# A change to a kernel

A Trainium2 kernel in Tile for eight cores. Each change is traced through the code before it is run; then its result is given, and at the end why.

## The inputs

From the reference program:

~~~python
D_MODEL = 1024
BATCH = 1
SEQ = 2048
DEPTH = 1
EXPAND = 2
D_INNER = EXPAND * D_MODEL
D_SB = D_INNER // 2
D_SSD = D_INNER - D_SB
SB_HEAD_DIM = 64
SB_HEADS = D_SB // SB_HEAD_DIM
SB_BLOCK = 128
SSD_HEAD_DIM = 64
SSD_HEADS = D_SSD // SSD_HEAD_DIM
SSD_GROUPS = 2
SSD_STATE = 128
SSD_CHUNK = 128
CONV_W = 4
CONV_DIM = D_SSD + 2 * SSD_GROUPS * SSD_STATE
D_IN_PROJ = 4 * D_SB + D_SSD + CONV_DIM + SSD_HEADS
EPS = 1e-6
kernel_name = "hymba_stickbreaking_ssd_layer"
_drawn_inputs = setup_float32
def setup_float32(seed: int = 0) -> dict:
    key = jax.random.key(0)
    ks = jax.random.split(key, 14)
    f32 = jnp.float32
    x = jax.random.normal(ks[0], (BATCH, SEQ, D_MODEL), f32)
    norm_w = 1.0 + 0.02 * jax.random.normal(ks[1], (DEPTH, D_MODEL), f32)
    w_in = jax.random.normal(ks[2], (DEPTH, D_MODEL, D_IN_PROJ), f32) * D_MODEL ** -0.5
    q_norm_w = 1.0 + 0.02 * jax.random.normal(ks[3], (DEPTH, SB_HEAD_DIM), f32)
    k_norm_w = 1.0 + 0.02 * jax.random.normal(ks[4], (DEPTH, SB_HEAD_DIM), f32)
    conv_w = jax.random.normal(ks[5], (DEPTH, CONV_W, CONV_DIM), f32) * CONV_W ** -0.5
    conv_b = 0.01 * jax.random.normal(ks[6], (DEPTH, CONV_DIM), f32)
    u = jax.random.uniform(ks[7], (DEPTH, SSD_HEADS), f32)
    dt0 = jnp.exp(u * (math.log(0.1) - math.log(0.001)) + math.log(0.001))
    dt_bias = dt0 + jnp.log(-jnp.expm1(-dt0))
    A_log = jnp.log(jax.random.uniform(ks[8], (DEPTH, SSD_HEADS), f32, minval=1.0, maxval=16.0))
    D_skip = 1.0 + 0.02 * jax.random.normal(ks[9], (DEPTH, SSD_HEADS), f32)
    sb_norm_w = 1.0 + 0.02 * jax.random.normal(ks[10], (DEPTH, D_SB), f32)
    ssd_norm_w = 1.0 + 0.02 * jax.random.normal(ks[11], (DEPTH, D_SSD), f32)
    w_out = jax.random.normal(ks[12], (DEPTH, D_INNER, D_MODEL), f32) * D_INNER ** -0.5
    return {"x": x, "norm_w": norm_w, "w_in": w_in, "q_norm_w": q_norm_w,
            "k_norm_w": k_norm_w, "conv_w": conv_w, "conv_b": conv_b,
            "dt_bias": dt_bias, "A_log": A_log, "D_skip": D_skip,
            "sb_norm_w": sb_norm_w, "ssd_norm_w": ssd_norm_w, "w_out": w_out}
def setup_float32(seed=0):
    import zlib
    import numpy as np
    out = dict(_drawn_inputs(seed))
    spreads = {}
    factors = {'q_norm_w': 8.0,
     'k_norm_w': 8.0,
     'conv_b': 7.279,
     'D_skip': 7.032,
     'sb_norm_w': 5.843,
     'ssd_norm_w': 5.686}
    for name, (base, spread) in spreads.items():
        noise = np.random.default_rng([zlib.crc32(name.encode()), seed]).standard_normal(out[name].shape)
        drawn = base * np.exp(spread * noise) if base else spread * noise
        out[name] = __import__('jax').numpy.asarray(drawn.astype(out[name].dtype))
    for name, factor in factors.items():
        out[name] = (out[name] * factor).astype(out[name].dtype)
    return out
def setup_inputs():
    return {k: jnp.asarray(v).astype(jnp.bfloat16) for k, v in setup_float32(0).items()}
~~~

## The kernel

This version passes the check below.

~~~python
from concourse import bass, mybir
F32 = mybir.dt.float32
BF = mybir.dt.bfloat16
AF = mybir.ActivationFunctionType
ALU = mybir.AluOpType
AX = mybir.AxisListType
EPS = 1e-6
NEG = -29952.0
def input_shard_spec():
    return {}
def hi16(ap):
    names = " ".join("abcd"[i] for i in range(len(ap.shape) - 2))
    v = ap.bitcast(BF)
    return v.rearrange(f"p {names} (f two) -> p {names} f two", two=2)[..., 1]
def kernel(tc, ins, outs):
    nc = tc.nc
    x, w_in, w_out, out = ins["x"], ins["w_in"], ins["w_out"], outs[0]
    PS = bass.MemoryType.PSUM
    groups = [list(range(8))]
    pid = nc.sync.partition_id()
    pid_act = nc.scalar.partition_id()
    NoSync = mybir.DependencyInfo(mybir.DependencyClass.NoSync, mybir.DependencyReason.DATA)
    def after(inst, prev):
        tc.add_manual_dep(inst.ins, prev.ins.name, NoSync, reason="engine order")
    from itertools import cycle
    stream = cycle(range(4))
    from contextlib import ExitStack
    es = ExitStack()
    with es, nc.allow_non_contiguous_dma(reason="small parameter loads"):
        cst = es.enter_context(tc.tile_pool(name="cst", bufs=1))
        per = es.enter_context(tc.tile_pool(name="per", bufs=1))
        ps = es.enter_context(tc.tile_pool(name="ps", bufs=1, space=PS))
        spp = es.enter_context(tc.tile_pool(name="spp", bufs=1))
        lat = spp
        def k2(name, shape, dt=F32):
            return spp.tile(shape, dt, name=name, tag="k2", bufs=6)
        def mmt(name, dt=F32, tag="mm", bufs=2):
            return ps.tile([128, 512 if dt == F32 else 1024], dt, name=name, tag=tag, bufs=bufs)
        st = per.tile([128, 2, 2, 1024], BF, name="st", tag="st", bufs=1)
        xo = st[:, 0]
        nc.sync.dma_start(out=xo[:, 0, :], in_=x[0, bass.ds(pid * 128, 128), :])
        nc.scalar.dma_start(out=xo[:, 1, :], in_=x[0, bass.ds(pid_act * 128 + 1024, 128), :])
        ident = cst.tile([128, 128], BF, name="ident")
        nc.gpsimd.memset(ident[:], 0.0)
        nc.gpsimd.affine_select(out=ident[:], in_=ident[:], compare_op=ALU.not_equal, fill=1.0, base=0, pattern=[[-1, 128]], channel_multiplier=1)
        mhalf = cst.tile([128, 8], F32, name="mhalf")
        nc.vector.memset(mhalf[:], -0.5)
        nw = cst.tile([128, 8], BF, name="nw")
        nc.sync.dma_start(out=nw[:], in_=ins["norm_w"][0, :].rearrange("(k p) -> p k", p=128))
        W1 = per.tile([128, 8, 386], BF, name="W1", tag="W1", bufs=1)
        W2 = per.tile([128, 8, 256], BF, name="W2", tag="W2", bufs=1)
        W3 = per.tile([128, 8, 192], BF, name="W3", tag="W3", bufs=1)
        grp4 = pid // 4 * 4
        def wload(dst, off):
            n = dst.shape[2]
            return nc.sync.dma_start(out=dst, in_=w_in[0, :, bass.ds(off, n)].rearrange("(k p) c -> p k c", p=128))
        for s in range(3):
            wload(W1[:, :, s * 128:(s + 1) * 128], pid * 128 + s * 1024)
        wload(W1[:, :, 384:386], pid * 2 + 6656)
        qkw = cst.tile([128, 2], BF, name="qkw")
        hp = cst.tile([128, 3, 2], BF, name="hp")
        for i, nm in enumerate(("dt_bias", "A_log", "D_skip")):
            nc.sync.dma_start(out=hp[:, i, :], in_=ins[nm][0:1, bass.ds(pid * 2, 2)].to_broadcast([128, 2]))
        for h in range(2):
            nc.sync.dma_start(out=qkw[h * 64:h * 64 + 64, 0:1], in_=ins["q_norm_w"][0, :].rearrange("(p o) -> p o", o=1))
            nc.sync.dma_start(out=qkw[h * 64:h * 64 + 64, 1:2], in_=ins["k_norm_w"][0, :].rearrange("(p o) -> p o", o=1))
        cw = cst.tile([128, 2, 5], BF, name="cw")
        onw = cst.tile([128, 16], BF, name="onw")
        def rsq(dst, src, scale, n):
            a = nc.gpsimd.tensor_scalar(out=dst, in0=src, scalar1=scale, scalar2=EPS, op0=ALU.mult, op1=ALU.add)
            return a, nc.gpsimd.tensor_tensor(out=dst, in0=dst, in1=mhalf[:, 0:n], op=ALU.pow)
        def late_loads(behind):
            ld = []
            ld.append(wload(W3[:, :, 0:128], pid * 128 + 5120))
            ld.append(wload(W3[:, :, 128:160], pid * 32 + 6144))
            ld.append(wload(W3[:, :, 160:192], pid * 32 + 6400))
            for i, rows, off in ((0, slice(0, 128), pid * 128), (1, slice(0, 32), pid * 32 + 1024), (1, slice(32, 64), pid * 32 + 1280)):
                n = rows.stop - rows.start
                ld.append(nc.sync.dma_start(out=cw[rows, i, 0:4], in_=ins["conv_w"][0, :, bass.ds(off, n)].rearrange("w p -> p w")))
                ld.append(nc.sync.dma_start(out=cw[rows, i, 4:5], in_=ins["conv_b"][0, bass.ds(off, n)].rearrange("(p o) -> p o", o=1)))
            for s in range(2):
                ld.append(wload(W2[:, :, s * 128:(s + 1) * 128], pid * 128 + (3 + s) * 1024))
            ld.append(nc.sync.dma_start(out=onw[:, 0:8], in_=ins["sb_norm_w"][0, :].rearrange("(k p) -> p k", p=128)))
            ld.append(nc.sync.dma_start(out=onw[:, 8:16], in_=ins["ssd_norm_w"][0, :].rearrange("(k p) -> p k", p=128)))
            for i in ld:
                tc.add_manual_dep(i.ins, behind.ins.name, mybir.DependencyInfo(mybir.DependencyClass.Sync, mybir.DependencyReason.DATA), reason="behind the all-gather")
        hT = [per.tile([128, 8, 8, 128], BF, name=f"hT{p}", tag="big", bufs=2) for p in range(2)]
        hown = [st[:, 1, p, :].rearrange("p (k t) -> p k t", k=8) for p in range(2)]
        for p in range(2):
            ssx = cst.tile([128, 1], F32, name=f"ssx{p}")
            hn = k2("hn", [128, 1024], BF)
            nc.scalar.activation(hn[:], xo[:, p, :], AF.Square, accum_out=ssx[:])
            rx = cst.tile([128, 1], F32, name=f"rx{p}")
            a, b = rsq(rx[:], ssx[:], 1.0 / 1024, 1)
            if p == 1:
                after(a, pw)
            pw = b
            nc.vector.tensor_scalar(out=hn[:], in0=xo[:, p, :], scalar1=rx[:], scalar2=None, op0=ALU.mult)
            tpp = mmt("tpx", BF)
            for k in range(8):
                nc.tensor.transpose(tpp[:, k * 128:(k + 1) * 128], hn[:, k * 128:(k + 1) * 128], ident[:])
            hw = nc.vector.tensor_tensor(out=hown[p], in0=tpp[:].rearrange("p (k t) -> p k t", k=8),
                                         in1=nw[:].unsqueeze(2).to_broadcast([128, 8, 128]), op=ALU.mult)
            with tc.collective(replica_groups=groups, stream=next(stream), shared_outs=[hT[p][:]], sems=1) as cc:
                (rs,) = cc.sems
                inc = cc.remote_dma_broadcast_einops(hT[p][:].rearrange("p r k t -> p r (k t)"), st[:, 1, p, :], remote_sem=rs, repeat="R p f -> S p R f")
                cc.wait_inc(rs, inc, acquire=[hT[p][:]])
        def h_tile(T, k):
            return hT[T // 8][:, T % 8, k, :]
        late_loads(hw)
        ones = cst.tile([128, 128], BF, name="ones")
        nc.vector.memset(ones[:], 1.0)
        nones = cst.tile([128, 128], BF, name="nones")
        nc.vector.memset(nones[:], -1.0)
        ntri = cst.tile([128, 128], BF, name="ntri")
        after(nc.gpsimd.affine_select(out=ntri[:], in_=nones[:], compare_op=ALU.is_gt, fill=0.0, base=0, pattern=[[-1, 128]], channel_multiplier=1), pw)
        zero = cst.tile([128, 128], BF, name="zero")
        nc.vector.memset(zero[:], 0.0)
        sbmask = cst.tile([128, 128], BF, name="sbmask")
        after(nc.gpsimd.affine_select(out=sbmask[:], in_=zero[:], compare_op=ALU.is_gt, fill=NEG, base=0, pattern=[[1, 128]], channel_multiplier=-1), pw)
        sdmask = cst.tile([128, 128], BF, name="sdmask")
        after(nc.gpsimd.affine_select(out=sdmask[:], in_=zero[:], compare_op=ALU.is_ge, fill=NEG, base=0, pattern=[[1, 128]], channel_multiplier=-1), pw)
        onesf = cst.tile([128, 128], F32, name="onesf")
        nc.vector.memset(onesf[:], 1.0)
        triuf = cst.tile([128, 128], F32, name="triuf")
        after(nc.gpsimd.affine_select(out=triuf[:], in_=onesf[:], compare_op=ALU.is_ge, fill=0.0, base=0, pattern=[[1, 128]], channel_multiplier=-1), pw)
        triu = cst.tile([128, 128], BF, name="triu")
        nc.vector.tensor_copy(triu[:], triuf[:])
        qz = [per.tile([128, 2048], BF, name=f"qz{h}") for h in range(2)]
        for h in range(2):
            nc.vector.memset(qz[h][64 - 64 * h:128 - 64 * h, :], 0.0)
        kT = per.tile([128, 2048], BF, name="kT")
        v = per.tile([128, 16, 128], BF, name="v")
        dtr = per.tile([128, 16, 2], F32, name="dtr")
        wqk = cst.tile([128, 1], F32, name="wqk")
        nc.vector.tensor_scalar(out=wqk[:], in0=qkw[:, 0:1], scalar1=qkw[:, 1:2], scalar2=0.125, op0=ALU.mult, op1=ALU.mult)
        def proj_qkv(T):
            acc = mmt("pqkv")
            for k in range(8):
                nc.tensor.matmul(acc[:, 0:386], lhsT=h_tile(T, k), rhs=W1[:, k, :], start=(k == 0), stop=(k == 7))
            rs_ = k2("raw", [128, 2, 4, 64])
            raw, sq = rs_[:, 0], rs_[:, 1]
            rf = raw.rearrange("p a b -> p (a b)")
            nc.scalar.copy(rf, acc[:, 0:256])
            nc.scalar.copy(v[:, T, :], acc[:, 256:384])
            nc.vector.tensor_tensor(out=dtr[:, T, :], in0=acc[:, 384:386], in1=hp[:, 0, :], op=ALU.add)
            nc.scalar.activation(sq.rearrange("p a b -> p (a b)"), rf, AF.Square)
            ss = cst.tile([128, 4], F32, name="ssq", tag="ssq", bufs=4)
            red = nc.vector.tensor_reduce(ss[:], sq, axis=AX.X, op=ALU.add)
            rq = cst.tile([128, 4], F32, name="rq", tag="rq", bufs=4)
            rsq(rq[:], ss[:], 1.0 / 64, 4)
            def scaled(nxt=None):
                qn = spp.tile([128, 4, 64], BF, name="qn", tag="qn", bufs=4)
                i = nc.vector.tensor_tensor(out=qn[:], in0=raw, in1=rq[:].unsqueeze(2).to_broadcast([128, 4, 64]), op=ALU.mult)
                if nxt is not None:
                    after(i, nxt)
                return qn
            return scaled, red
        def turn_qk(T, qn):
            tq = mmt("tq", BF, tag="tp", bufs=1)
            qf = qn[:].rearrange("p a b -> p (a b)")
            nc.tensor.transpose(tq[:, 0:128], qf[:, 0:128], ident[:])
            nc.tensor.transpose(tq[:, 128:256], qf[:, 128:256], ident[:])
            sl = slice(T * 128, T * 128 + 128)
            for h in range(2):
                hs = slice(64 * h, 64 * h + 64)
                nc.vector.tensor_scalar(out=qz[h][hs, sl], in0=tq[hs, 0:128], scalar1=wqk[hs, :], scalar2=None, op0=ALU.mult)
            nc.scalar.copy(kT[:, sl], tq[:, 128:256])
        xbc_t = per.tile([128, 3, 2048], BF, name="xbc", tag="xbc", bufs=1)
        xbc = [xbc_t[:, i, :] for i in range(3)]
        cwf = cst.tile([128, 2, 5], F32, name="cwf")
        dgs = {}
        def late_constants(behind):
            for i, n in enumerate(NCH):
                after(nc.vector.tensor_copy(cwf[0:n, i, :], cw[0:n, i, :]), behind)
                dgs[i] = spp.tile([128, 4, 128], BF, name="dg", tag="dg", bufs=2)
                for t in range(4):
                    nc.vector.tensor_scalar(out=dgs[i][0:n, t, 0:n], in0=ident[0:n, 0:n], scalar1=cwf[0:n, i, t:t + 1], scalar2=None, op0=ALU.mult)
        U = {}
        NCH = (128, 64)
        conv_out = [xbc[0], None]
        def proj_xbc(i, q4):
            n = NCH[i]
            if q4 == 0:
                if i == 1:
                    conv_out[1] = e3a[0:64, 0, :]
            acc = mmt("pc")
            for k in range(8):
                nc.tensor.matmul(acc[0:n, :], lhsT=W3[:, k, i * 128:i * 128 + n], rhs=hT[q4 // 2][:, 4 * (q4 % 2):4 * (q4 % 2) + 4, k, :], start=(k == 0), stop=(k == 7))
            u = spp.tile([128, 516], BF, name="U", tag="U", bufs=3)
            if q4 == 0:
                nc.vector.memset(u[0:n, 0:3], 0.0)
            else:
                nc.vector.tensor_copy(u[0:n, 0:3], U[i, q4 - 1][0:n, 512:515])
            (nc.scalar.copy if i else nc.vector.tensor_copy)(u[0:n, 3:515], acc[0:n, :])
            U[i, q4] = u
        def conv(i, q4):
            n = NCH[i]
            cv = mmt("cv")
            for t in range(4):
                nc.tensor.matmul(cv[0:n, :], lhsT=dgs[i][0:n, t, 0:n], rhs=U[i, q4][0:n, t:t + 512], start=(t == 0), stop=(t == 3))
            co = conv_out[i][:, 512 * q4:512 * q4 + 512]
            if i:
                nc.scalar.activation(co, cv[0:n, :], AF.Identity, bias=cwf[0:n, i, 4:5])
            else:
                nc.vector.tensor_scalar(out=co, in0=cv[0:n, :], scalar1=cwf[0:n, i, 4:5], scalar2=None, op0=ALU.add)
            if (i, q4) == (1, 3):
                share_bc()
        bcd = nc.dram_tensor("bc_all", [512, 2048], BF)
        def share_bc():
            with tc.collective(replica_groups=groups, stream=next(stream), shared_outs=[bcd[:, :]], sems=1) as cc:
                (rs,) = cc.sems
                inc = cc.remote_dma_broadcast_einops(bcd[:, :], conv_out[1], remote_sem=rs, repeat="R p f -> S (R p) f")
                cc.wait_inc(rs, inc, acquire=[bcd[:, :]])
            bv = bcd[:, :].rearrange("(r k p) f -> r k p f", k=2, p=32)
            for k in range(2):
                for r in range(4):
                    nc.sync.dma_start(out=xbc[1 + k][32 * r:32 * r + 32, :], in_=bv[bass.ds(grp4 + r, 1), k, :, :].rearrange("o p f -> (o p) f"))
        zh = per.tile([128, 16, 256], BF, name="zh", tag="st", bufs=1)
        def proj_z(T):
            acc = mmt("pz")
            for k in range(8):
                nc.tensor.matmul(acc[:, 0:256], lhsT=h_tile(T, k), rhs=W2[:, k, :], start=(k == 0), stop=(k == 7))
            nc.vector.tensor_copy(zh[:, T, :], acc[:, 0:256])
        Et = {}
        e3a = per.tile([128, 6, 2048], BF, name="e3a", tag="e3", bufs=1)
        def alloc_e(Q):
            if Q == 0:
                e0 = per.tile([128, 2, 1280], BF, name="e0", tag="L1", bufs=1)
            elif Q == 2:
                e2 = per.tile([128, 4, 2048], BF, name="e2", tag="Eo", bufs=1)
            elif Q == 3:
                e3 = per.tile([128, 6, 2048], BF, name="e3", tag="e3", bufs=1)
            for J in range(Q + 1):
                for h in range(2):
                    if Q == 0:
                        Et[Q, J, h] = e0[:, h, :]
                    elif J == Q:
                        Et[Q, J, h] = per.tile([128, 1280], BF, name=f"E{Q}{J}{h}", tag="Ed", bufs=4)[:]
                    elif Q == 1:
                        Et[Q, J, h] = e3a[:, 2 + h, :]
                    elif Q == 3:
                        Et[Q, J, h] = e3[:, 2 * J + h, :]
                    else:
                        Et[Q, J, h] = e2[:, 2 * J + h, :]
        DOFF = [0, 512, 896, 1152]
        def evw(Q, J, h, b):
            if J == Q:
                return Et[Q, J, h][:, DOFF[b]:DOFF[b] + 512 - 128 * b], 128 * b
            return Et[Q, J, h][:, 512 * b:512 * b + 512], 0
        G = {}
        Yd = {}
        class Step:
            def __init__(self, u, Q, j1, h):
                self.u, self.Q, self.j1, self.h = u, Q, j1, h
                self.diag = j1 >= 4 * Q
                self.offs = [max(0, 128 * (j - 4 * Q)) for j in (j1, j1 - 1)]
            def first(self):
                S = spp.tile([128, 1024], F32, name="S", tag="S", bufs=4)
                self.z, self.S = [], []
                at = 0
                Q, h = self.Q, self.h
                for a in range(2):
                    j, off = self.j1 - a, self.offs[a]
                    n = 512 - off
                    z = mmt("z", tag=f"z{self.u % 2}", bufs=2)
                    nc.tensor.matmul(z[:, 0:n], lhsT=kT[:, j * 128:(j + 1) * 128], rhs=qz[h][:, Q * 512 + off:Q * 512 + 512], start=True, stop=True)
                    if self.diag:
                        nc.tensor.matmul(z[:, 0:128], lhsT=ident[:], rhs=sbmask[:], start=False, stop=True, skip_group_check=True)
                    nc.scalar.activation(S[:, at:at + n], z[:, 0:n], AF.Softplus)
                    self.z.append(z)
                    self.S.append(S[:, at:at + n])
                    at += n
                self.out = None
                self.Y = [None, self.S[0]]
                if self.diag:
                    last = self.j1 % 4 == 1
                    if last:
                        self.Y[0] = Yd[Q, h]
                        self.Y[1] = self.grow(Yd[Q, h], self.S[0])
                    if not last or Q > 0:
                        self.out = Yd[Q, h] = self.grow(self.Y[1], self.S[1])
                elif self.j1 > 1:
                    self.out = self.S
            def grow(self, Y, S):
                n = S.shape[1]
                Y2 = k2("Y", [128, 512])
                nc.gpsimd.tensor_copy(Y2[:, 0:128], S[:, 0:128])
                nc.gpsimd.tensor_tensor(out=Y2[:, 128:n], in0=Y, in1=S[:, 128:n], op=ALU.add)
                return Y2[:, 0:n]
            def second(self):
                for a in range(2):
                    z, S, Y = self.z[a], self.S[a], self.Y[a]
                    n = S.shape[1]
                    nc.tensor.matmul(z[:, 0:n], lhsT=ntri[:], rhs=hi16(S), start=False, stop=True, skip_group_check=True)
                    if Y is not None:
                        nc.tensor.matmul(z[:, n - Y.shape[1]:n], lhsT=nones[:], rhs=hi16(Y), start=False, stop=True, skip_group_check=True)
                    j = self.j1 - a
                    nc.vector.tensor_tensor(out=evw(self.Q, j // 4, self.h, j % 4)[0], in0=z[:, 0:n], in1=S, op=ALU.subtract)
        def carry(Q, J, Ys):
            cs = mmt("cs", tag="cs", bufs=1)
            for h in range(2):
                src = Ys[h] if isinstance(Ys[h], list) else [Ys[h]]
                for i in range(4):
                    for n, y in enumerate(src):
                        nc.tensor.matmul(cs[:, h * 4 + i:h * 4 + i + 1], lhsT=hi16(y[:, i * 128:(i + 1) * 128]), rhs=ones[:, 0:1], start=(n == 0), stop=(n == len(src) - 1))
            if J == 2 * Q:
                G[Q] = cst.tile([128, 6, 8], F32, name=f"R{Q}")
                nc.vector.tensor_copy(G[Q][:, J - 1, :], cs[:, 0:8])
            else:
                nc.vector.tensor_tensor(out=G[Q][:, J - 1, :], in0=cs[:, 0:8], in1=G[Q][:, J, :], op=ALU.add)
        def gates(Q):
            z4 = zh[:, 4 * Q:4 * Q + 4, :]
            nc.scalar.activation(z4, z4, AF.Silu)
        def silu_xbc(i, hf):
            xb = xbc[i][:, 1024 * hf:1024 * hf + 1024]
            nc.scalar.activation(xb, xb, AF.Silu)
        grecv = [[lat.tile([128, 8, 2, 64], BF, name=f"gr{i}{p}") for p in range(2)] for i in range(2)]
        PAIR = {0: (0, 0), 1: (0, 1), 2: (1, 0), 3: (1, 1)}
        def exchange(i, Q, gsend):
            p, q = PAIR[Q]
            dst = grecv[i][p][:, :, q, :]
            with tc.collective(replica_groups=groups, stream=next(stream), shared_outs=[dst], sems=1) as cc:
                (rs,) = cc.sems
                inc = cc.remote_dma_broadcast_einops(dst, gsend[:], remote_sem=rs, rearrange="R p S f -> S p R f")
                cc.wait_inc(rs, inc, acquire=[dst])
        def send4(i, g, Q, cp=nc.vector.tensor_copy):
            tp = mmt("tg", BF, tag="tp", bufs=1)
            for a in range(4):
                nc.tensor.transpose(tp[:, a * 128:(a + 1) * 128], g[:, a, :], ident[:])
            gsend = lat.tile([128, 8, 64], BF, name="gs", tag="gs", bufs=2)
            cp(gsend[:].rearrange("p a b -> p (a b)"), tp[:, 0:512])
            exchange(i, Q, gsend)
        oacc, Gq = {}, {}
        def exp_g(Q):
            if Q > 0:
                Gq[Q] = cst.tile([128, 6, 2, 4], F32, name=f"G{Q}")
                nc.scalar.activation(Gq[Q][:, 0:2 * Q].rearrange("p a b c -> p (a b c)"), G[Q][:, 0:2 * Q, :].rearrange("p a b -> p (a b)"), AF.Exp, scale=-1.0)
        def exp_e(Q, J, h):
            E = Et[Q, J, h]
            nc.scalar.activation(E, E, AF.Exp)
        def pv(Q, J, half):
            o = mmt("o")
            ov = o[:].rearrange("p (i h d) -> p i h d", i=4, h=2)
            for i in range(4):
                for h in range(2):
                    bs = [b for b in half if J < Q or b <= i]
                    for n, b in enumerate(bs):
                        e, off = evw(Q, J, h, b)
                        nc.tensor.matmul(ov[:, i, h, :], lhsT=e[:, i * 128 - off:i * 128 - off + 128], rhs=v[:, 4 * J + b, 64 * h:64 * h + 64],
                                         start=(n == 0), stop=(n == len(bs) - 1))
            if J == Q:
                oacc[Q] = lat.tile([128, 4, 2, 64], F32, name="oacc", tag="oacc", bufs=3)
                nc.vector.tensor_copy(oacc[Q][:], ov)
            else:
                acc = oacc[Q]
                tmp = k2("otmp", [128, 4, 2, 64])
                gb = Gq[Q][:, 2 * J + half[0] // 2, :, :].rearrange("p h i -> p i h").unsqueeze(3).to_broadcast([128, 4, 2, 64])
                nc.vector.tensor_tensor(out=tmp[:], in0=ov, in1=gb, op=ALU.mult)
                nc.gpsimd.tensor_tensor(out=acc[:], in0=acc[:], in1=tmp[:], op=ALU.add)
        def pv_list(Q):
            r = [(0.9, lambda: pv(Q, Q, (0, 1, 2, 3)))]
            for J in range(Q - 1, -1, -1):
                for half in ((2, 3), (0, 1)):
                    r.append((0.6, lambda J=J, half=half: pv(Q, J, half)))
            return r
        def attn_end(Q):
            g = lat.tile([128, 4, 128], BF, name="gsb", tag="gb", bufs=1)
            nc.vector.tensor_tensor(out=g[:], in0=oacc[Q][:].rearrange("p i h d -> p i (h d)"), in1=zh[:, 4 * Q:4 * Q + 4, 0:128], op=ALU.mult)
            return lambda: send4(0, g, Q)
        dts = per.tile([128, 32], F32, name="dts")
        ab = cst.tile([128, 2], F32, name="ab")
        dtb = dts[:].rearrange("p (a b) -> p a b", b=2)
        dA = lat.tile([128, 16, 2], F32, name="dA")
        dAh = lat.tile([128, 32], BF, name="dAh")
        dAl = lat.tile([128, 32], BF, name="dAl")
        acs = lat.tile([128, 32], F32, name="acs")
        ea = lat.tile([128, 16, 2], F32, name="ea")
        de = lat.tile([128, 16, 2], F32, name="de")
        dec = lat.tile([128, 16, 2], F32, name="dec")
        diagD = cst.tile([128, 128], BF, name="diagD")
        state = lat.tile([128, 128], F32, name="state")
        fl = lambda t: t[:].rearrange("p a b -> p (a b)")
        nab = cst.tile([128, 2], F32, name="nab")
        def ssd_da():
            nc.vector.tensor_tensor(out=dA[:], in0=dtb, in1=nab[:].unsqueeze(1).to_broadcast([128, 16, 2]), op=ALU.mult)
            nc.vector.tensor_copy(dAh[:], fl(dA))
            nc.vector.tensor_tensor(out=dAl[:], in0=fl(dA), in1=dAh[:], op=ALU.subtract)
        def ssd_setup():
            a1 = mmt("a1", tag="cs", bufs=1)
            nc.tensor.matmul(a1[:, 0:32], lhsT=triuf[:], rhs=fl(dA), start=True, stop=True)
            a2 = mmt("a2")
            nc.tensor.matmul(a2[:, 0:32], lhsT=onesf[:], rhs=fl(dA), start=True, stop=True)
            nc.vector.tensor_copy(acs[:], a1[:, 0:32])
            dd = lat.tile([128, 32], F32, name="dd")
            nc.vector.tensor_tensor(out=dd[:], in0=a2[:, 0:32], in1=acs[:], op=ALU.subtract)
            nc.scalar.activation(fl(de), dd[:], AF.Exp)
            nc.scalar.activation(fl(ea), acs[:], AF.Exp)
            nc.scalar.activation(fl(dec), a2[:, 0:32], AF.Exp)
            for h in range(2):
                hsl = slice(64 * h, 64 * h + 64)
                nc.vector.tensor_scalar(out=diagD[:, hsl], in0=ident[:, hsl], scalar1=hp[:, 2, h:h + 1], scalar2=None, op0=ALU.mult)
            nc.gpsimd.memset(state[:], 0.0)
        Lt, wts, xds = {}, {}, {}
        La = [per.tile([128, 4, 2, 2, 128], BF, name=f"L{i}", tag=f"W{1 + 2 * i}", bufs=1) for i in range(0)]
        def ssd_seg(p2):
            c2 = 2 * p2
            if p2 % 4 == 0:
                La.append(per.tile([128, 4, 2, 2, 128], BF, name=f"L{p2 // 4}", tag=("W1", "L1")[p2 // 4], bufs=1))
            ar = mmt("ar")
            for a in range(4):
                ch = c2 * 2 + a
                sl = ar[:, a * 128:(a + 1) * 128]
                nc.tensor.matmul(sl, lhsT=dAh[:, ch:ch + 1].to_broadcast([128, 128]), rhs=triu[:], start=True, stop=False)
                nc.tensor.matmul(sl, lhsT=dAl[:, ch:ch + 1].to_broadcast([128, 128]), rhs=triu[:], start=False, stop=False)
                nc.tensor.matmul(sl, lhsT=ident[:], rhs=sdmask[:], start=False, stop=True)
            seg = k2("seg", [128, 4, 128])
            nc.vector.tensor_tensor(out=seg[:], in0=ar[:].rearrange("p (a t) -> p a t", a=4), in1=acs[:, c2 * 2:c2 * 2 + 4].unsqueeze(2).to_broadcast([128, 4, 128]), op=ALU.subtract)
            Lt[p2] = La[p2 // 4][:, p2 % 4], seg
        def ssd_exp(p2):
            L, seg = Lt[p2]
            nc.scalar.activation(L.rearrange("p c h t -> p (c h t)"), seg[:].rearrange("p a t -> p (a t)"), AF.Exp)
        def ssd_a(p2):
            cb = mmt("cb")
            for a in range(2):
                cs = slice((2 * p2 + a) * 128, (2 * p2 + a) * 128 + 128)
                nc.tensor.matmul(cb[:, a * 128:a * 128 + 128], lhsT=xbc[1][:, cs], rhs=xbc[2][:, cs], start=True, stop=True)
            wt = lat.tile([128, 2, 2, 128], BF, name="wt", tag="wt", bufs=3)
            cbs = lat.tile([128, 2, 128], BF, name="cbs", tag="cbs", bufs=1)
            nc.scalar.copy(cbs[:].rearrange("p c t -> p (c t)"), cb[:, 0:256])
            nc.vector.tensor_tensor(out=wt[:], in0=cbs[:].unsqueeze(2).to_broadcast([128, 2, 2, 128]), in1=Lt[p2][0], op=ALU.mult)
            tp = mmt("tx", BF, tag="tp", bufs=1)
            for a in range(2):
                cs = slice((2 * p2 + a) * 128, (2 * p2 + a) * 128 + 128)
                nc.tensor.transpose(tp[:, a * 128:a * 128 + 128], xbc[0][:, cs], ident[:])
                nc.tensor.transpose(tp[:, 256 + a * 128:384 + a * 128], xbc[1][:, cs], ident[:])
            dt2 = dtb[:, 2 * p2:2 * p2 + 2, :].rearrange("p a b -> p (a b)").unsqueeze(2).to_broadcast([128, 4, 64])
            de2 = de[:, 2 * p2:2 * p2 + 2, :].rearrange("p a b -> p (a b)").unsqueeze(2).to_broadcast([128, 4, 64])
            xdt = lat.tile([128, 4, 64], BF, name="xdt", tag="xdt", bufs=3)
            nc.vector.tensor_tensor(out=xdt[:], in0=tp[:, 0:256].rearrange("p (h d) -> p h d", d=64), in1=dt2, op=ALU.mult)
            bt = lat.tile([128, 256], BF, name="bt", tag="bt", bufs=2)
            nc.scalar.copy(bt[:], tp[:, 256:512])
            xde = lat.tile([128, 4, 64], BF, name="xde", tag="xde", bufs=2)
            nc.gpsimd.tensor_tensor(out=xde[:], in0=xdt[:], in1=de2, op=ALU.mult)
            wts[p2] = wt, xdt, bt, xde
        gss = {}
        stbs = {}
        def ssd_s(p2):
            wt, xdt, bt, xde = wts[p2]
            st = mmt("st", tag="cs", bufs=1)
            for a in range(2):
                if 2 * p2 + a < 15:
                    nc.tensor.matmul(st[:, a * 128:a * 128 + 128], lhsT=bt[:, a * 128:a * 128 + 128], rhs=xde[:, 2 * a:2 * a + 2, :].rearrange("p h d -> p (h d)"), start=True, stop=True)
            sts = lat.tile([128, 2, 128], F32, name="sts", tag="sts", bufs=1)
            cp = nc.scalar.copy
            if p2 < 7:
                cp(sts[:].rearrange("p a b -> p (a b)"), st[:, 0:256])
            else:
                cp(sts[:, 0, :], st[:, 0:128])
            for a in range(2):
                c = 2 * p2 + a
                stb = lat.tile([128, 128], BF, name="stb", tag="stb", bufs=6)
                nc.gpsimd.tensor_copy(stb[:], state[:])
                stbs[c] = stb
                if c < 15:
                    s2 = state[:].rearrange("p (h d) -> p h d", h=2)
                    nc.gpsimd.tensor_tensor(out=s2, in0=s2, in1=dec[:, c, :].unsqueeze(2).to_broadcast([128, 2, 64]), op=ALU.mult)
                    nc.gpsimd.tensor_tensor(out=state[:], in0=state[:], in1=sts[:, a, :], op=ALU.add)
        def ssd_b(p2):
            wt, xdt, bt, xde = wts[p2]
            yy = mmt("yy")
            yd, yo = yy[:, 0:256], yy[:, 256:512]
            for a in range(2):
                c = 2 * p2 + a
                cs = slice(c * 128, c * 128 + 128)
                y = yd[:, a * 128:a * 128 + 128]
                nc.tensor.matmul(y, lhsT=xbc[0][:, cs], rhs=diagD[:], start=True, stop=True)
                for h in range(2):
                    nc.tensor.matmul(y[:, 64 * h:64 * h + 64], lhsT=wt[:, a, h, :], rhs=xdt[:, 2 * a + h, :], start=False, stop=True, skip_group_check=True)
                nc.tensor.matmul(yo[:, a * 128:a * 128 + 128], lhsT=xbc[2][:, cs], rhs=stbs[c][:], start=True, stop=True)
            c2 = 2 * p2
            y1 = k2("y1", [128, 4, 64])
            y1f = y1[:].rearrange("p a d -> p (a d)")
            nc.vector.tensor_tensor(out=y1[:], in0=yo.rearrange("p (a d) -> p a d", d=64), in1=ea[:, c2:c2 + 2, :].rearrange("p a b -> p (a b)").unsqueeze(2).to_broadcast([128, 4, 64]), op=ALU.mult)
            nc.vector.tensor_tensor(out=y1f, in0=yd, in1=y1f, op=ALU.add)
            Q, half = divmod(p2, 2)
            if half == 0:
                gss[Q] = lat.tile([128, 4, 128], BF, name="gssd", tag="g", bufs=2)
            g = gss[Q][:, 2 * half:2 * half + 2, :]
            nc.gpsimd.tensor_tensor(out=g, in0=y1f.rearrange("p (a b) -> p a b", a=2), in1=zh[:, c2:c2 + 2, 128:256], op=ALU.mult)
        wo = [None, None]
        xrs = [None]
        def load_wo():
            xr = per.tile([128, 2, 1024], BF, name="xr", tag="W2", bufs=1)
            xrs[0] = xr
            for Q, (p, q) in PAIR.items():
                nc.sync.dma_start(out=xr[64 * q:64 * q + 64, p, :], in_=x[0, bass.ds(pid * 64 + Q * 512, 64), :])
            for i in range(2):
                wo[i] = per.tile([128, 8, 1024], BF, name=f"wo{i}", tag="big", bufs=2)
            for m in (*range(8, 16), *range(8)):
                w = wo[m // 8][:, m % 8, :]
                nc.sync.dma_start(out=w, in_=w_out[0, m * 128:(m + 1) * 128, :])
        def squares(src):
            sq = k2("sqg", [128, src.shape[1], src.shape[2] * (src.shape[3] if len(src.shape) > 3 else 1)], BF)
            dst = sq[:] if len(src.shape) == 3 else sq[:].rearrange("p s (q t) -> p s q t", q=2)
            nc.vector.tensor_tensor(out=dst, in0=src, in1=src, op=ALU.mult)
            return sq
        def rnorm(sq, hs, name):
            sp = mmt("ssg", tag="cs", bufs=1)
            for s in range(8):
                nc.tensor.matmul(sp[hs, 0:1], lhsT=sq[:, s, :], rhs=ones[:, 0:1], start=(s == 0), stop=(s == 7))
            r = cst.tile([128, 1], F32, name=name)
            nc.vector.tensor_copy(r[hs, :], sp[hs, 0:1])
            nc.gpsimd.tensor_scalar(out=r[hs, :], in0=r[hs, :], scalar1=1.0 / 1024, scalar2=EPS, op0=ALU.mult, op1=ALU.add)
            nc.gpsimd.tensor_tensor(out=r[hs, :], in0=r[hs, :], in1=mhalf[hs, 0:1], op=ALU.pow)
            return r
        def prep(i, g, hurry=False):
            sq = squares(g)
            wb = onw[:, 8 * i:8 * i + 8].unsqueeze(2)
            g3 = g if len(g.shape) == 3 else g.rearrange("p s q t -> p s (q t)")
            gw = k2("gw", [128, 8, 64], BF)[:] if hurry else g3
            nc.vector.tensor_tensor(out=gw, in0=g3, in1=wb.to_broadcast([128, 8, g3.shape[2]]), op=ALU.mult)
            return sq, gw
        def half(i, pr, hs, base, out, name, done=None, hurry=False):
            sq, gw = pr
            rr = []
            def piece(n):
                ns = NS[n]
                op = mmt("op", tag="mm", bufs=2)
                for s in range(8):
                    nc.tensor.matmul(op[hs, :], lhsT=gw[:, s], rhs=wo[i][:, s, ns], start=(s == 0), stop=(s == 7))
                if n == 0 and not rr:
                    rr.append(rnorm(sq, hs, name))
                nc.vector.scalar_tensor_tensor(out=out[hs, ns], in0=op[hs, :], scalar=rr[0][hs, :], in1=base[hs, ns], op0=ALU.mult, op1=ALU.add)
                if done:
                    done(ns)
            if hurry:
                rr.append(rnorm(sq, hs, name))
            piece(0)
            return lambda: piece(1)
        def share(ob, Qs, ns):
            p, q0 = PAIR[Qs[0]]
            if p not in shared:
                shared[p] = per.tile([128, 8, 1024], BF, name=f"ofull{p}", tag="Eo", bufs=1)
            ofull = shared[p][:, :, ns]
            P = slice(64 * q0, 64 * q0 + 64 * len(Qs))
            dst = ofull[P]
            with tc.collective(replica_groups=groups, stream=next(stream), shared_outs=[dst], sems=1) as cc:
                (rs,) = cc.sems
                inc = cc.remote_dma_broadcast_einops(dst, ob[P, ns], remote_sem=rs, repeat="R p f -> S p R f")
                cc.wait_inc(rs, inc, acquire=[dst])
            for Q in Qs:
                hs = slice(64 * PAIR[Q][1], 64 * PAIR[Q][1] + 64)
                nc.sync.dma_start(out=out[0, Q * 512:Q * 512 + 512, ns].rearrange("(s t) d -> t s d", t=64), in_=ofull[hs])
        shared = {}
        NS = [slice(0, 512), slice(512, 1024)]
        ALL = slice(0, 128)
        pre = {}
        def prep_q(Q):
            p, q = PAIR[Q]
            pre[0, Q] = prep(0, grecv[0][p][:, :, q, :], Q == 3)
        def prep_p(i, p):
            pre[i, p] = prep(i, grecv[i][p][:])
        def half_ssd(p):
            t = per.tile([128, 1024], F32, name=f"ot{p}", tag=("W3", "L1")[p], bufs=1)
            return t, half(1, pre.pop((1, p)), ALL, xrs[0][:, p, :], t, f"rd{p}")
        def half_sb(p, t):
            ob = ob_[0][:, p, :]
            return half(0, pre.pop((0, 0)), ALL, t, ob, f"rb{p}", lambda ns: share(ob, (0, 1), ns))
        def half_sb_q(Q, t, ob):
            p, q = PAIR[Q]
            return half(0, pre.pop((0, Q)), slice(64 * q, 64 * q + 64), t, ob, f"rq{Q}", lambda ns: share(ob, (Q,), ns), Q == 3)
        fill = []
        credit = [0.0]
        tq_wait, cv_wait = [], []
        def pull(budget):
            credit[0] += budget
            while fill and credit[0] > 0:
                c, f = fill.pop(0)
                f()
                credit[0] -= c
            credit[0] = min(credit[0], 0.0)
        def drain():
            while fill:
                fill.pop(0)[1]()
            credit[0] = 0.0
        sc_wait = []
        def scale_next(red=None):
            if sc_wait:
                T, f = sc_wait.pop(0)
                tq_wait.append((T, f(red)))
        def qkv_piece(T):
            f, red = proj_qkv(T)
            scale_next(red)
            if T == 6:
                late_constants(red)
            sc_wait.append((T, f))
            if len(tq_wait) > 2:
                turn_qk(*tq_wait.pop(0))
        def turn_next():
            if not tq_wait:
                scale_next()
            if tq_wait:
                turn_qk(*tq_wait.pop(0))
        def xbc_piece(i, q4):
            proj_xbc(i, q4)
            if cv_wait:
                fill.insert(0, (1.05, lambda c=cv_wait.pop(0): conv(*c)))
            cv_wait.append((i, q4))
        u0 = [0]
        def attend(Q, step):
            alloc_e(Q)
            steps = []
            for j1 in range(4 * Q + 3, 0, -2):
                for h in range(2):
                    steps.append(Step(u0[0], Q, j1, h))
                    u0[0] += 1
            steps[0].first()
            pend = None
            for u, sp in enumerate(steps):
                pull(step)
                if u + 1 < len(steps):
                    steps[u + 1].first()
                sp.second()
                if pend:
                    carry(*pend)
                    pend = None
                J = sp.j1 // 2
                if sp.h == 1 and 0 < J <= 2 * Q:
                    pend = (Q, J, [steps[u - 1].out, sp.out])
                    if not sp.diag:
                        carry(*pend)
                        pend = None
        def exps(Q, J):
            for h in range(2):
                exp_e(Q, J, h)
                pull(1.15 if J == Q else 1.8)
        with tc.manual_schedule(engines={mybir.EngineType.PE, mybir.EngineType.Activation}):
            def turns(T1):
                while tq_wait and tq_wait[0][0] <= T1:
                    turn_next()
            def do(c, f):
                fill.append((c, f))
            nc.scalar.activation(ab[:], hp[:, 1, :], AF.Exp)
            nc.vector.tensor_scalar(out=nab[:], in0=ab[:], scalar1=-1.0, scalar2=None, op0=ALU.mult)
            for T in range(7):
                qkv_piece(T)
            for T in range(7, 11):
                do(1.7, lambda T=T: qkv_piece(T))
            attend(0, 1.9)
            drain()
            xb = [(2.1, lambda c=(i, q4): xbc_piece(*c)) for i in (1, 0) for q4 in range(4)]
            for T in range(11, 16):
                do(1.7, lambda T=T: qkv_piece(T))
            fill += xb[0:3]
            attend(1, 1.9)
            turns(11)
            fill += xb[3:5]
            for T in range(8):
                do(1.06, lambda T=T: proj_z(T))
                if T < 4:
                    do(0.15, turn_next)
            attend(2, 1.9)
            while tq_wait or sc_wait:
                fill.pop(0)[1]()
            nc.scalar.activation(dts[:], dtr[:].rearrange("p a b -> p (a b)"), AF.Softplus)
            ssd_da()
            fill += xb[5:]
            do(1.05, lambda: conv(*cv_wait.pop(0)))
            exp_g(1)
            exp_g(2)
            ends = {}
            p0, p1, p2_ = pv_list(0), pv_list(1), pv_list(2)
            exps(0, 0)
            exps(1, 1)
            fill[0:0] = p0
            exps(1, 0)
            ssd_setup()
            fill[0:0] = p1[:1]
            fill[2:2] = p1[1:2]
            fill[4:4] = p1[2:3]
            for p2 in range(2):
                ssd_seg(p2)
            exps(2, 2)
            for J in (1, 0):
                exps(2, J)
                for p2 in range(4 - 2 * J, 6 - 2 * J):
                    ssd_seg(p2)
                for p2 in range(2 - 2 * J, 4 - 2 * J):
                    ssd_exp(p2)
                    pull(0.5)
            for p2 in range(6, 8):
                ssd_seg(p2)
            for p2 in range(4, 8):
                ssd_exp(p2)
                pull(0.5)
            zs = [(1.06, lambda T=T: proj_z(T)) for T in range(8, 16)]
            for a in range(5):
                fill += [p2_[a], zs.pop(0)]
            fill += zs
            ends = {}
            def end(Q):
                ends[Q] = attn_end(Q)
            for Q in range(2):
                gates(Q)
                pull(0.9)
            for Q in range(2):
                fill[3 + Q:3 + Q] = [(0.0, lambda Q=Q: end(Q))]
                do(0.3, lambda Q=Q: ends[Q]())
            for hf in range(2):
                for i in (1, 2, 0):
                    if i == 0 and cv_wait:
                        while cv_wait:
                            fill.pop(0)[1]()
                    silu_xbc(i, hf)
                    pull(0.9)
            drain()
            gates(2)
            gates(3)
            load_wo()
            order = []
            for p2 in range(9):
                if p2 < 8:
                    order.append((0.55, lambda p2=p2: ssd_a(p2)))
                if p2 > 0:
                    order.append((0.25, lambda p2=p2: ssd_s(p2 - 1)))
                if p2 > 1:
                    order.append((0.6, lambda p2=p2: ssd_b(p2 - 2)))
                    if p2 in (5, 7):
                        order.append((0.3, lambda Q=p2 // 2 - 2: send4(1, gss[Q], Q, nc.scalar.copy)))
            order.append((0.6, lambda: ssd_b(7)))
            ts, ob_, later_ = {}, {}, {}
            def hd(p):
                ts[p], later_[1, p] = half_ssd(p)
            def alloc_ob():
                ob_[0] = per.tile([128, 2, 1024], BF, name="obs", tag="W1", bufs=1)
            def hq(Q):
                later_[0, Q] = half_sb_q(Q, ts[1], ob_[0][:, 1, :])
            def hb():
                later_[0, 4] = half_sb(0, ts[0])
            fill += order[:2]
            do(0.0, lambda: end(2))
            fill += order[2:4]
            do(0.3, lambda: ends[2]())
            fill += order[4:]
            do(0.0, alloc_ob)
            do(0.0, lambda: prep_p(1, 0))
            do(0.3, lambda: send4(1, gss[2], 2, nc.scalar.copy))
            do(0.0, lambda: prep_p(0, 0))
            do(2.2, lambda: hd(0))
            do(0.3, lambda: send4(1, gss[3], 3, nc.scalar.copy))
            do(2.1, lambda: later_[1, 0]())
            do(2.2, hb)
            do(2.1, lambda: later_[0, 4]())
            attend(3, 0.8)
            pvs = pv_list(3)
            exp_g(3)
            exps(3, 3)
            do(*pvs.pop(0))
            do(0.0, lambda: prep_p(1, 1))
            do(0.0, lambda: prep_q(2))
            for J in (2, 1, 0):
                exps(3, J)
                fill += pvs[:2]
                del pvs[:2]
                if J == 2:
                    do(2.2, lambda: hd(1))
                    do(2.1, lambda: later_[1, 1]())
            drain()
            e3_ = attn_end(3)
            hq(2)
            e3_()
            later_[0, 2]()
            prep_q(3)
            hq(3)
            later_[0, 3]()
~~~

## The check

Each version is built for the chip and then run in the instruction-level simulator with its race detector on. The run must end, and the outputs must be finite and agree with the reference within bounds. A version can fail by a data race, a semaphore race, a deadlock, NaN or inf, wrong values, a read of memory that it has not written, or a refusal by the build. The simulator fills memory that was never written with NaN and refuses most reads of bytes that still belong to an earlier tile. Tile gives a tile its slot at its first write; tiles of one tag take their slots in the order in which the code first writes them, while other ready work may be reordered; a deadlock over slots is found when the kernel is built. The race detector takes semaphore waits and drains, with what follows from them, as order. Queue order serves between TensorE's matmuls and transposes, except in the row-tile case below; on another engine it does not order a compute instruction's write after an earlier compute instruction's read, whatever the distance. It also counts as data races, when nothing orders them, two engines on one PSUM bank and 32-partition quadrant, reads included; two matmuls from different row tiles of one tiling mode into one bank and quadrant; and two Pool instructions in which different Q7 cores both read or both write the same 16 partitions, the cores being counted from each operand's start partition. A wait on an engine's compute instruction covers its earlier compute instructions. Most reads of SBUF or PSUM bytes last written under another tensor's name are refused, padding included.

## Change 1, to the kernel above

~~~diff
--- before.py
+++ after.py
@@ -34,6 +34,12 @@
         lat = spp
         def k2(name, shape, dt=F32):
             return spp.tile(shape, dt, name=name, tag="k2", bufs=6)
+        turned = []
+        def turn(name):
+            if not turned:
+                turned.extend([ps.tile([128, 2, 512], BF, name="tp"), 0])
+            turned[1] ^= 1
+            return turned[0][:, turned[1], :]
         def mmt(name, dt=F32, tag="mm", bufs=2):
             return ps.tile([128, 512 if dt == F32 else 1024], dt, name=name, tag=tag, bufs=bufs)
         st = per.tile([128, 2, 2, 1024], BF, name="st", tag="st", bufs=1)
@@ -157,7 +163,7 @@
                 return qn
             return scaled, red
         def turn_qk(T, qn):
-            tq = mmt("tq", BF, tag="tp", bufs=1)
+            tq = turn("tq")
             qf = qn[:].rearrange("p a b -> p (a b)")
             nc.tensor.transpose(tq[:, 0:128], qf[:, 0:128], ident[:])
             nc.tensor.transpose(tq[:, 128:256], qf[:, 128:256], ident[:])
@@ -325,7 +331,7 @@
                 inc = cc.remote_dma_broadcast_einops(dst, gsend[:], remote_sem=rs, rearrange="R p S f -> S p R f")
                 cc.wait_inc(rs, inc, acquire=[dst])
         def send4(i, g, Q, cp=nc.vector.tensor_copy):
-            tp = mmt("tg", BF, tag="tp", bufs=1)
+            tp = turn("tg")
             for a in range(4):
                 nc.tensor.transpose(tp[:, a * 128:(a + 1) * 128], g[:, a, :], ident[:])
             gsend = lat.tile([128, 8, 64], BF, name="gs", tag="gs", bufs=2)
@@ -357,7 +363,7 @@
                 tmp = k2("otmp", [128, 4, 2, 64])
                 gb = Gq[Q][:, 2 * J + half[0] // 2, :, :].rearrange("p h i -> p i h").unsqueeze(3).to_broadcast([128, 4, 2, 64])
                 nc.vector.tensor_tensor(out=tmp[:], in0=ov, in1=gb, op=ALU.mult)
-                nc.gpsimd.tensor_tensor(out=acc[:], in0=acc[:], in1=tmp[:], op=ALU.add)
+                (nc.vector if (Q, J) == (3, 0) else nc.gpsimd).tensor_tensor(out=acc[:], in0=acc[:], in1=tmp[:], op=ALU.add)
         def pv_list(Q):
             r = [(0.9, lambda: pv(Q, Q, (0, 1, 2, 3)))]
             for J in range(Q - 1, -1, -1):
@@ -429,7 +435,7 @@
             cbs = lat.tile([128, 2, 128], BF, name="cbs", tag="cbs", bufs=1)
             nc.scalar.copy(cbs[:].rearrange("p c t -> p (c t)"), cb[:, 0:256])
             nc.vector.tensor_tensor(out=wt[:], in0=cbs[:].unsqueeze(2).to_broadcast([128, 2, 2, 128]), in1=Lt[p2][0], op=ALU.mult)
-            tp = mmt("tx", BF, tag="tp", bufs=1)
+            tp = turn("tx")
             for a in range(2):
                 cs = slice((2 * p2 + a) * 128, (2 * p2 + a) * 128 + 128)
                 nc.tensor.transpose(tp[:, a * 128:a * 128 + 128], xbc[0][:, cs], ident[:])
@@ -726,7 +732,7 @@
                     order.append((0.25, lambda p2=p2: ssd_s(p2 - 1)))
                 if p2 > 1:
                     order.append((0.6, lambda p2=p2: ssd_b(p2 - 2)))
-                    if p2 in (5, 7):
+                    if p2 in (4, 6):
                         order.append((0.3, lambda Q=p2 // 2 - 2: send4(1, gss[Q], Q, nc.scalar.copy)))
             order.append((0.6, lambda: ssd_b(7)))
             ts, ob_, later_ = {}, {}, {}
@@ -742,35 +748,38 @@
             do(0.0, lambda: end(2))
             fill += order[2:4]
             do(0.3, lambda: ends[2]())
-            fill += order[4:]
+            fill += order[4:22]
             do(0.0, alloc_ob)
             do(0.0, lambda: prep_p(1, 0))
-            do(0.3, lambda: send4(1, gss[2], 2, nc.scalar.copy))
             do(0.0, lambda: prep_p(0, 0))
             do(2.2, lambda: hd(0))
-            do(0.3, lambda: send4(1, gss[3], 3, nc.scalar.copy))
+            fill += order[22:24]
             do(2.1, lambda: later_[1, 0]())
             do(2.2, hb)
+            fill += order[24:25]
             do(2.1, lambda: later_[0, 4]())
+            do(0.3, lambda: send4(1, gss[2], 2, nc.scalar.copy))
             attend(3, 0.8)
             pvs = pv_list(3)
             exp_g(3)
+            fill += order[25:]
             exps(3, 3)
             do(*pvs.pop(0))
-            do(0.0, lambda: prep_p(1, 1))
-            do(0.0, lambda: prep_q(2))
+            do(0.3, lambda: send4(1, gss[3], 3))
             for J in (2, 1, 0):
                 exps(3, J)
+                if J == 2:
+                    do(0.0, lambda: prep_q(2))
                 fill += pvs[:2]
                 del pvs[:2]
-                if J == 2:
-                    do(2.2, lambda: hd(1))
-                    do(2.1, lambda: later_[1, 1]())
             drain()
             e3_ = attn_end(3)
+            prep_p(1, 1)
+            hd(1)
+            e3_()
+            later_[1, 1]()
+            prep_q(3)
             hq(2)
-            e3_()
             later_[0, 2]()
-            prep_q(3)
             hq(3)
             later_[0, 3]()
~~~

### Trace

1. The hunks in order.
 - `turn` is added: one PSUM tile `tp` of [128, 2, 512] BF, handed out as alternating halves.
 - `turn_qk`, `send4` and `ssd_a` use it in place of a fresh tile of tag `tp`, bufs=1.
 - `pv(3, 0, ·)` adds into `oacc` on VectorE instead of Pool.
 - The SSD sends Q 0 and 1 move from p2 5 and 7 to p2 4 and 6.
 - `order[4:]` is cut into 4:22, 22:24, 24:25 and 25:, with the pieces placed among `hd(0)`, `hb` and `exps(3, 3)`. Sends 2 and 3 move, and send 3 copies on VectorE.
 - In the tail, `prep_p(1, 1)`, `hd(1)` and `later_[1, 1]` follow the drain. `prep_q(2)` is queued after `exps(3, 2)`, and `prep_q(3)` comes before `hq(2)`.

2. PSUM space. `[128, 2, 512]` BF is 2·512·2 = 2048 bytes, one bank. The tags are mm 2, z0 2, z1 2, cs 1 and tp 1, which makes 8 banks. The three old users of tag `tp` are all replaced, so nothing else competes for that slot. Half 1 starts at byte 1024, which is aligned, and `ssd_a` reaches column 512 exactly. The space closes.

3. Can TensorE transpose into one half while VectorE or ScalarE still reads the other? Take the first three calls: `turned[1] ^= 1` gives half 1, then 0, then 1. Call 2 writes half 0 while call 1's readers, `qz[h][hs, sl]` on VectorE and `nc.scalar.copy(kT...)`, read half 1 of the same bank. The byte ranges are disjoint, but by the Trainium skill's PSUM page two engines on one bank and quadrant collide even at disjoint columns. A byte-range dependency alone would therefore leave a race. Tile tracks PSUM by bank: any pair of accesses by two engines to one bank within a tensor is serialized. Both halves belong to the one tile `tp`, so call 2's transposes wait for call 1's readers. The same rule puts the ScalarE read of columns 128:256 after the VectorE reads. `manual_schedule` fixes engine order; the dependencies and semaphores still come from the access history. The bank closes for `ssd_a` (VectorE on 0:256, ScalarE on 256:512) and for `send4` too.

4. Are the written-bits disturbed? A 2-byte transpose overwrites and never accumulates, clearing bits but not data. The bank holds transposes only, so half 0's data survives a transpose into half 1. Each reader takes only columns its own transposes wrote: 0:256 in `turn_qk`, 0:512 elsewhere. All bytes carry the single name `tp`, and all outputs are unit step with even length.

5. Could bank waits make a cycle with the fixed TensorE and ScalarE orders? Every such wait points from a later traced instruction to an earlier one, and the two manual orders are also trace order. The tile holds its slot to the end, but nobody else asks for that tag. No cycle arises.

6. VectorE add for (3, 0): `acc[:]` and `tmp[:]` are F32 SBUF tiles starting at partition 0, legal for VectorE. The earlier adds into `oacc[3]` are on Pool, so the cross-engine read after write takes a semaphore. `attn_end(3)` then reads `oacc[3]` on VectorE after a same-engine write, which Tile also tracks.

7. Indices of `order`: a0 0, a1 1, s0 2, a2 3, s1 4, b0 5, a3 6, s2 7, b1 8, a4 9, s3 10, b2 11, send0 12, a5 13, s4 14, b3 15, a6 16, s5 17, b4 18, send1 19, a7 20, s6 21, b5 22, s7 23, b6 24, b7 25. For p2 = 4 and 6, `p2 // 2 - 2` is 0 and 1. `gss[0]` is filled by b0 and b1 (5, 8), before 12; `gss[1]` by b2 and b3 (11, 15), before 19. `gss[2]` is filled by b4 and b5, before its send; `gss[3]` by b6 and b7, before its own. Tag `g` has two slots: b4 reuses `gss[0]` after send0, and b6 reuses `gss[1]` after send1. Each transfer reads a complete tile.

8. Slots inside the SSD part. `wt` and `xdt` have bufs=3: at a7 the tiles of a5, a6 and a7 live, and b5 is next to free one. `stb` has bufs=6: before b5, chunks 10 to 13 live; after it s7 adds 14 and 15, so 12 to 15 live. The split never places an s or an a ahead of what frees its slot. `bt` and `xde`, bufs=2, are unchanged in order.

9. Running `pull` by hand. `attend(3, 0.8)` has 16 steps, 12.8 in all. Costs are 2.2 through `ends[2]`, 10.05 through s6, 12.25 through `hd(0)` and 12.85 through b5, so s7 is left with credit −0.05. `exps(3, 3)` pops s7 and `later_[1, 0]`. `exps(3, 2)` pops `hb`, b6 and `later_[0, 4]`. `exps(3, 1)` pops send2, b7, pv(3,3), send3, `prep_q(2)` and one pv. `exps(3, 0)` pops three pv calls, and `drain()` takes the last two. `alloc_ob` runs before `hb`, `exp_g(3)` before any pv(3, J<3), and pv(3,3) creates `oacc[3]` first.

10. Does tag `k2` (6 slots) jam? A tight stretch is the diagonal of `attend(3)`: the two `Yd` plus two tiles for each head at j1=13 make six. The items pulled there, up to b0 and a3 at cost 3.6, are the same as before the diff. The preps come at cost 10.05, near step 12, where no `Y` tile is made. Later b5's `y1` sits beside at most the `sqg` of (0,0). In the tail the `sqg` of (0,2), `sqg` of (0,3) and `gw` of (0,3) hold three slots, and `sqg` of (1,1) is freed by `hd(1)`. No jam.

11. Sources of the preps. `prep_p(1, 0)` needs SSD sends 0 and 1, both in `order[4:22]`, queued ahead. `prep_p(1, 1)` needs sends 2 and 3, popped before the drain ends. `prep_q(2)` reads half q=0 of `grecv[0][1]`, filled by `ends[2]()`; its in-place multiply leaves q=1 alone. `prep_q(3)` follows `e3_()`, whose exchange fills q=1, and the acquire orders the read.

12. The tail. `hd(1)` sets `ts[1]` and `later_[1, 1]`. It writes columns 0:512 of `ot1`, then `later_[1, 1]` writes 512:1024, both before `hq(2)`. Tag `L1`: `La[1]` is last read by a7, long before. `ofull1` takes tag `Eo` after `ofull0`'s output DMAs, and shares 0 and 1 precede it. `prep_q(3)` waiting on its exchange may delay VectorE's work for `hq(2)`, but that exchange needs only `e3_()`, which no core places behind `hq(2)`.

13. Collectives: the number is unchanged and every core traces the same order, so stream numbers agree. Each `grecv` piece is still written once. `gs` has two slots, each freed by its own send.

14. Weighing. The riskiest new access is the transpose into one half of the `tp` bank while the other half is being read; Tile's same-bank serialization within a tensor closes it. The order slices and slots close by count. The forecast is a pass, with residual doubt on bank tracking through the half slices.

Verdict before the run: it passes the check (chance of passing: 84 in 100).

### Result

The version passed the check.

## Why change 1 passed

A near version read memory that it had not written, or went out of bounds:

~~~text
concourse.bass_interp.WorkerFailure: Worker process crashed during simulation: 1 (exit code 1), 2 (exit code 1), 3 (exit code 1), 4 (exit code 1), 5 (exit code 1), 6 (exit code 1), 7 (exit code 1), 8 (exit code 1)
Worker 1 raised RuntimeError: Attempt to read data for sbuf tensor gr10_236 (id: 46) accessed memory that's partially uninitialized
(The other workers' errors are in this exception's `raised`, and on stderr.)
~~~

From that version to this one:

~~~diff
--- before.py
+++ after.py
@@ -733,5 +733,5 @@
                 if p2 > 1:
                     order.append((0.6, lambda p2=p2: ssd_b(p2 - 2)))
-                    if p2 in (5, 7):
+                    if p2 in (4, 6):
                         order.append((0.3, lambda Q=p2 // 2 - 2: send4(1, gss[Q], Q, nc.scalar.copy)))
             order.append((0.6, lambda: ssd_b(7)))
@@ -749,14 +749,13 @@
             fill += order[2:4]
             do(0.3, lambda: ends[2]())
-            fill += order[4:19]
+            fill += order[4:22]
             do(0.0, alloc_ob)
             do(0.0, lambda: prep_p(1, 0))
             do(0.0, lambda: prep_p(0, 0))
-            fill += order[19:21]
             do(2.2, lambda: hd(0))
-            fill += order[21:23]
+            fill += order[22:24]
             do(2.1, lambda: later_[1, 0]())
             do(2.2, hb)
-            fill += order[23:25]
+            fill += order[24:25]
             do(2.1, lambda: later_[0, 4]())
             do(0.3, lambda: send4(1, gss[2], 2, nc.scalar.copy))
~~~

The easiest place to break was `prep_p(1, 0)`. It runs `prep(i, grecv[i][p][:])`, so it reads both q halves of `grecv[1][0]`, the tile named `gr10`. By `PAIR`, half q=0 comes from SSD send 0 and half q=1 from SSD send 1, so both exchanges must be traced before the read.

With `if p2 in (4, 6):`, send 0 is entry 12 of `order` and send 1 is entry 19. `fill += order[4:22]` queues both ahead of `do(0.0, lambda: prep_p(1, 0))`, and `pull` pops from the front. `cc.wait_inc(rs, inc, acquire=[dst])` then holds that later read until the count has arrived (from the code and the settled rule on `acquire`).

In the near version, `if p2 in (5, 7):` puts send 0 at entry 15 and send 1 at entry 22. Its `fill += order[4:19]` holds only send 0. Send 1 waits in `order[21:23]`, after `prep_p(1, 0)` and `hd(0)`. An acquire covers this core's later reads and writes of the buffer, not its earlier ones, so half q=1 was read unwritten. The message says the same: `gr10_236` "accessed memory that's partially uninitialized". The tile is named there; the reading instruction is not, and it is likely the multiply in `squares`.

The trace in hindsight. Steps 7 and 11 decided it: step 7's recount puts send 0 at 12 and send 1 at 19, and step 11 ties both to `prep_p(1, 0)` through `order[4:22]`. The recount of step 9 also agrees: 10.05 through s6, 12.85 through b5, credit −0.05 after 12.8. Step 14 ranked the alternating halves of the `tp` bank above this ordering and kept "residual doubt on bank tracking through the half slices"; the pass settles that doubt for the simulator's race detector, while a chip run is not run. It likewise settles the slot questions of steps 8 and 10 for this build.

To carry over. When a queued work list is re-sliced by index, recount the list with its inserted sends, and check that every send filling a receive tile is queued before the first read of the whole tile, since `acquire` holds only later accesses.
